# A change to a kernel

A Trainium2 kernel in Tile. Each change is traced through the code before it is run; then its result is given, and at the end why.

## The inputs

From the reference program:

~~~python
D_MODEL = 2048
BATCH = 1
SEQ = 256
DEPTH = 1
CHUNK = 64
N_BRANCH = 4
BRANCH = 512
CONV_W = 3
GLA_HEADS = 4
GLA_DK = 64
GLA_DV = 128
GLA_KEY = GLA_HEADS * GLA_DK
GLA_LOW_RANK = 16
GLA_LOGIT_NORM = 16.0
DIFF_HEADS = 4
DIFF_D = 64
Q_BLOCK = 128
RWKV_HEADS = 8
RWKV_HD = 64
RWKV_DECAY_LORA = 96
RWKV_AAA_LORA = 96
RWKV_MV_LORA = 64
RWKV_GATE_LORA = 256
D_FF = -(-8 * D_MODEL // (3 * 256)) * 256
RMS_EPS = 1e-6
HEAD_EPS = 1e-5
RWKV_GN_EPS = 64e-5
NEG_INF = -1e30
CONV_SIZES = (BRANCH, BRANCH, BRANCH)
GLA_SIZES = (GLA_KEY, GLA_KEY, GLA_HEADS * GLA_DV, BRANCH, GLA_LOW_RANK)
DIFF_SIZES = (DIFF_HEADS * 2 * DIFF_D,) * 3
RWKV_SIZES = (BRANCH, BRANCH, BRANCH, RWKV_DECAY_LORA, RWKV_AAA_LORA, RWKV_GATE_LORA)
GATE_SIZE = N_BRANCH * D_MODEL
TOP_SIZES = (sum(CONV_SIZES), sum(GLA_SIZES), sum(DIFF_SIZES), sum(RWKV_SIZES), GATE_SIZE)
N_IN = sum(TOP_SIZES)
kernel_name = 'hybrid_chunk_causal_gated_merge'
_first_inputs = setup_inputs
~~~

The reference program's inputs, by name, type and shape:

~~~text
x: float32 [1, 256, 2048]
norm_mix_pre: float32 [1, 2048]
w_in: float32 [1, 2048, 14800]
conv_w: float32 [1, 3, 512]
gla_wa2: float32 [1, 16, 256]
gla_ba: float32 [1, 256]
gla_norm: float32 [1, 128]
diff_lq1: float32 [1, 64]
diff_lk1: float32 [1, 64]
diff_lq2: float32 [1, 64]
diff_lk2: float32 [1, 64]
diff_norm: float32 [1, 128]
rw_mu: float32 [1, 1984]
rw_w0: float32 [1, 512]
rw_w2: float32 [1, 96, 512]
rw_a0: float32 [1, 512]
rw_a2: float32 [1, 96, 512]
rw_g2: float32 [1, 256, 512]
rw_kk: float32 [1, 512]
rw_ka: float32 [1, 512]
rw_rk: float32 [1, 512]
rw_lnw: float32 [1, 512]
rw_lnb: float32 [1, 512]
rw_v0: float32 [0, 512]
rw_v1: float32 [0, 512, 64]
rw_v2: float32 [0, 64, 512]
w_branch: float32 [1, 4, 512, 2048]
w_out: float32 [1, 2048, 2048]
norm_mix_post: float32 [1, 2048]
norm_ffn_pre: float32 [1, 2048]
w_gate: float32 [1, 2048, 5632]
w_up: float32 [1, 2048, 5632]
w_down: float32 [1, 5632, 2048]
norm_ffn_post: float32 [1, 2048]
~~~

## The kernel

This version passes the check below. Parts that the changes do not touch are left out, as marked.

~~~python
import math
import numpy as np
import concourse.bass as bass
import concourse.tile as tile
from concourse import mybir
F32 = mybir.dt.float32
F32R = mybir.dt.float32r
I32 = mybir.dt.int32
AF = mybir.ActivationFunctionType
ALU = mybir.AluOpType
AX = mybir.AxisListType
PSUM = bass.MemoryType.PSUM
# ... lines 13 to 19 left out
CCOL = {}
# ... lines 21 to 23 left out
    CCOL[_k] = (_n, _w)
# ... lines 25 to 61 left out
def rwkv_mixer(e, Zr, Zk, Zv, Zl, wa, g2, out_hi, out_lo):
    tc, nc = e.tc, e.nc
    V, S, G, T = nc.vector, nc.scalar, nc.gpsimd, nc.tensor
    vec, ident = e.vec, e.ident
    def m4(name, shape=(128, 4, 256), dt=F32):
        return e.M.tile(list(shape), dt, tag="m4", name=name)
    def pair(name, shape):
        return [m4(name, shape) for _ in range(2)]
    def vc(k, i, p=128):
        o = VCOL[k][0] + i
        return vec[:p, o:o + 1]
# ... lines 73 to 76 left out
    for q, (n, Z) in enumerate((("l", Zl), ("k", Zk), ("r", Zr), ("v", Zv))):
        t = m4("zm_" + n)
        mo = {"r": 0, "k": 4, "v": 8, "l": 12}[n]
        if n == "l":
            parts = [(96, 0, 2), (128, 2, 4)]
        else:
            parts = [(128, 0, 4)]
        for p, a, b in parts:
            V.tensor_tensor(t[:p, a:b, :], Z[:p, a:b, 0:256], Z[:p, a:b, 1:257], op=ALU.subtract)
            for i in range(a, b):
                V.scalar_tensor_tensor(t[:p, i, :], t[:p, i, :], vc("mu", mo + i, p), Z[:p, i, 1:257],
                                       op0=ALU.mult, op1=ALU.add)
# ... lines 89 to 94 left out
    for ft in range(4):
        ps = e.ps()
        T.matmul(ps[:, 0:256], wa[:96, 0, ft * 128:(ft + 1) * 128], zl[:96, 0, :], start=True, stop=True)
        S.activation(LW[:, ft, :], ps[:, 0:256], AF.Tanh, bias=half[:, ft:ft + 1], scale=0.5)
    for ft in range(4):
        ps = e.ps()
        T.matmul(ps[:, 0:256], wa[:96, 1, ft * 128:(ft + 1) * 128], zl[:96, 1, :], start=True, stop=True)
        S.activation(A[:, ft, :], ps[:, 0:256], AF.Tanh, bias=half[:, 4 + ft:5 + ft], scale=0.5)
    for ft in range(4):
        ps = e.ps()
        for j in range(2):
            T.matmul(ps[:, 0:256], g2[:, j, ft * 128:(ft + 1) * 128], zl[:, 2 + j, :], start=j == 0, stop=j == 1)
        S.copy(Gt[:, ft, :], ps[:, 0:256])
    ch = 0.5 * math.exp(-0.5)
    V.tensor_scalar(LW, LW, -ch, -ch, op0=ALU.mult, op1=ALU.add)
    C = m4("C")
    for ft in range(4):
        V.tensor_tensor_scan(C[:, ft, :], e.reset, LW[:, ft, :], 0.0, op0=ALU.mult, op1=ALU.add)
    Pm = m4("Pm")
    G.tensor_tensor(Pm, C, LW, op=ALU.subtract)
# ... lines 115 to 118 left out
    S.activation(Pi, C, AF.Exp, scale=-1.0)
    Pc = e.M.tile([128, 4, 4], F32, tag="Pc", name="Pc")
    G.tensor_copy(Pc, P.rearrange("p f (c t) -> p f c t", t=64)[:, :, :, 63])
    KK = m4("KK")
    G.tensor_tensor(KK, zm["k"], vb("kk", 256), op=ALU.mult)
    sq = m4("sq")
    S.activation(sq, KK, AF.Square)
    ps = e.ps()
    rn = e.M.tile([128, 2, 8], F32, tag="rn", name="rn")
    for i in range(2):
        for ft in range(4):
            T.matmul(ps[:, i * 8:i * 8 + 8], sq[:, ft, i * 128:(i + 1) * 128], e.sel[:, ft, :], start=ft == 0, stop=ft == 3)
    V.tensor_scalar(rn, ps[:, 0:16].rearrange("p (i h) -> p i h", i=2), 1e-24, None, op0=ALU.max)
    G.tensor_tensor(rn, rn, e.mhalf.unsqueeze(2).to_broadcast([128, 2, 8]), op=ALU.pow)
# ... lines 133 to 135 left out
    for fp in range(2):
        ps = e.ps()
        pv = ps.rearrange("p (f t) -> p f t", f=2)
        for f in range(2):
            ft = 2 * fp + f
            for i in range(2):
                T.transpose(pv[:, f, i * 128:(i + 1) * 128], RR[:, i, ft * 128:(ft + 1) * 128], ident)
        V.tensor_tensor(KK[:, 2 * fp:2 * fp + 2, :], KK[:, 2 * fp:2 * fp + 2, :], pv, op=ALU.mult)
    KP = m4("KP")
    V.tensor_scalar(KP, A, 0.5, -0.5, op0=ALU.mult, op1=ALU.add)
    for ft in range(4):
        V.tensor_scalar(KP[:, ft, :], KP[:, ft, :], vc("ka", ft), 1.0, op0=ALU.mult, op1=ALU.add)
    V.tensor_tensor(KP, KP, zm["k"], op=ALU.mult)
    V.tensor_scalar(A, A, 0.5, 0.5, op0=ALU.mult, op1=ALU.add)
    V.tensor_tensor(A, A, KK, op=ALU.mult)
    RK = m4("RK")
    G.tensor_tensor(RK, zm["r"], KP, op=ALU.mult)
    G.tensor_tensor(RK, RK, vb("rk", 256), op=ALU.mult)
    BV = m4("BV")
    for fp in range(2):
        ps = e.ps()
# ... lines 157 to 160 left out
    for fp in range(2):
# ... lines 162 to 164 left out
        V.tensor_tensor(o3(KB, 0), v3(A), v3(Pi), op=ALU.mult)
        G.tensor_tensor(o3(KB, 1), v3(KP), v3(Pi), op=ALU.mult)
        G.tensor_tensor(o3(QA, 1), v3(zm["r"]), v3(P), op=ALU.mult)
# ... lines 168 to 172 left out
    for c in range(4):
        ps = e.ps()
        for ft in range(4):
            if c == 0:
                T.transpose(ps[0:64, ft * 128:(ft + 1) * 128], vz[:, ft, 0:64], ident)
            else:
                T.transpose(ps[:, ft * 128:(ft + 1) * 128], vz[:, ft, c * 64 - 64:c * 64 + 64], ident)
# ... lines 180 to 184 left out
    for c in range(4):
        t = m4("AM", (128, 4, 2, 128))
        for hh in range(2):
            ps = e.ps()
            sl = slice(64 * hh, 64 * hh + 64)
# ... lines 190 to 194 left out
    for c in range(4):
        ps = e.ps()
        for ft in range(4):
            T.transpose(ps[:, ft * 128:(ft + 1) * 128], kb(ft, c), ident)
# ... lines 199 to 208 left out
    G.memset(NN, 0.0)
    nf = NN.rearrange("p a b -> p (a b)")
    G.memset(nf[:, 0:1024:33], 1.0)
    for k in range(31, 0, -1):
        w = 32 - k
        G.tensor_tensor(tmp[:, 0:k, 0:w], D[:, 0:k, k:k + 1].to_broadcast([64, k, w]),
                        NN[:, k:k + 1, k:32].to_broadcast([64, k, w]), op=ALU.mult)
        G.tensor_tensor(NN[:, 0:k, k:32], NN[:, 0:k, k:32], tmp[:, 0:k, 0:w], op=ALU.add)
# ... lines 217 to 227 left out
    for hf in range(2):
        ms = slice(16 * hf, 16 * hf + 16)
        N = N2t[hf]
        G.memset(N[32:64, :, 0:32], 0.0)
        nc.gpsimd.dma_start(N[0:32, :, 0:32], nd[16 * hf:16 * hf + 16].rearrange("m s t -> s m t"))
        nc.gpsimd.dma_start(N[32:64, :, 32:64], nd[32 + 16 * hf:48 + 16 * hf].rearrange("m s t -> s m t"))
        Zt = m4("Zt", (32, 16, 32))
        ps = e.ps()
        for mm in range(16):
            m = hf * 16 + mm
            T.matmul(ps[0:32, mm * 32:(mm + 1) * 32], AM[m // 8][0:32, m % 8, 32:64], T1[:, m, :], start=True, stop=True)
        V.tensor_copy(Zt, ps[0:32].rearrange("p (m x) -> p m x", m=16))
        ps = e.ps()
        for mm in range(16):
            T.matmul(ps[0:32, mm * 32:(mm + 1) * 32], Zt[:, mm, :], N2[:, hf * 16 + mm, :], start=True, stop=True)
        V.tensor_copy(N[0:32, :, 32:64], ps[0:32].rearrange("p (m x) -> p m x", m=16))
    hp = e.tc.high_priority(offset=2 * e.boost)
    hp.__enter__()
    pf = [e.psl(), e.psl()]
    Sb = None
    for c in range(4):
# ... lines 249 to 256 left out
        X = e.M.tile([128, 8, 64], F32, tag="X", name="X", bufs=2)
        V.tensor_copy(X[0:64], p1[0:64].rearrange("p (h v) -> p h v", h=8))
        p2 = e.ps()
        for h in range(8):
            T.matmul(p2[0:64, h * 64:(h + 1) * 64], N2t[c // 2][:, (c % 2) * 8 + h, :], X[0:64, h, :], start=True, stop=True)
# ... lines 262 to 265 left out
        if c < 3:
# ... lines 267 to 270 left out
            MP = e.M.tile([128, 4, 128], F32, tag="MP", name="MP", bufs=1)
            G.tensor_tensor(MP, e.bones.unsqueeze(1).to_broadcast([128, 4, 128]), Pc[:, :, c:c + 1].to_broadcast([128, 4, 128]), op=ALU.mult)
            Sn = e.M.tile([128, 4, 128], F32, tag="Sb", name="Sb", bufs=2)
# ... lines 274 to 276 left out
            else:
                V.tensor_tensor(Sn, p3v, Sb, op=ALU.add)
# ... lines 279 to 282 left out
        O = X
        Oq = e.M.tile([128, 8, 64], F32, tag="Oq", name="Oq", bufs=1)
        st = e.M.tile([128, 2, 8], F32, tag="st", name="st", bufs=2)
        r = slice(64, 128)
        ov = p1[r].rearrange("p (h v) -> p h v", h=8)
        S.copy(O[r], ov)
        V.tensor_reduce(st[r, 0], O[r], axis=AX.X, op=ALU.add)
        V.tensor_scalar(st[r, 0], st[r, 0], 1.0 / 64, None, op0=ALU.mult)
        V.tensor_tensor(O[r], O[r], st[r, 0].unsqueeze(2).to_broadcast([64, 8, 64]), op=ALU.subtract)
        S.activation(Oq[r], O[r], AF.Square)
        V.tensor_reduce(st[r, 1], Oq[r], axis=AX.X, op=ALU.add)
        V.tensor_scalar(st[r, 1], st[r, 1], 1.0 / 64, 64e-5, op0=ALU.mult, op1=ALU.add)
        G.tensor_tensor(st[r, 1], st[r, 1], e.mhalf[64:128].to_broadcast([64, 8]), op=ALU.pow)
        V.tensor_tensor(O[r], O[r], st[r, 1].unsqueeze(2).to_broadcast([64, 8, 64]), op=ALU.mult)
        for ft in range(4):
            T.transpose(pf[ft // 2][:, (ft % 2) * 256 + c * 64:(ft % 2) * 256 + c * 64 + 64],
                        O[r, 2 * ft:2 * ft + 2, :].rearrange("p h v -> p (h v)"), ident[64:128, 64:128])
        if c < 3:
            hp = e.tc.high_priority(offset=2 * e.boost)
# ... lines 302 to 304 left out
    for ft in range(4):
        V.tensor_scalar(OF[:, ft, :], pf[ft // 2][:, (ft % 2) * 256:(ft % 2) * 256 + 256], vc("lnw", ft), vc("lnb", ft),
                        op0=ALU.mult, op1=ALU.add)
    G.tensor_tensor(OF, OF, BV, op=ALU.add)
    G.tensor_tensor(OF, OF, Gt, op=ALU.mult)
    S.copy(out_hi, OF)
    V.tensor_tensor(out_lo, OF, out_hi.bitcast(F32), op=ALU.subtract)
FMAX = 3.4028234663852886e38
def split_out(e, ps, gain, hi, lo):
    e.nc.scalar.activation(hi, ps, AF.Copy, scale=gain)
    e.nc.vector.scalar_tensor_tensor(lo, ps, gain, hi.bitcast(F32), op0=ALU.mult, op1=ALU.subtract)
def head_norm_out(e, po, i, mul, ot, scale4):
    nc = e.nc
    V, S = nc.vector, nc.scalar
    sq = e.T_.tile([128, 512], F32, tag="hsq", name="hsq")
    V.tensor_scalar(sq, po, 2.0 ** 64, -(2.0 ** 64), op0=ALU.min, op1=ALU.max)
    S.activation(sq, sq, AF.Square, scale=2.0 ** -8)
    st = e.T_.tile([128, 4], F32, tag="hst", name="hst", bufs=2)
    ok = e.T_.tile([128, 4], F32, tag="hok", name="hok", bufs=2)
    V.tensor_reduce(st, sq.rearrange("p (h x) -> p h x", h=4), axis=AX.X, op=ALU.add)
    top = FMAX * 2.0 ** -16
    V.tensor_scalar(ok, st, top, None, op0=ALU.is_le)
    V.tensor_scalar(st, st, top, 2.0 ** 16 * scale4 / 128.0, op0=ALU.min, op1=ALU.mult)
    V.tensor_scalar(st, st, scale4 * 1e-5, None, op0=ALU.add)
    e.nc.gpsimd.tensor_tensor(st, st, e.mhalf.to_broadcast([128, 4]), op=ALU.pow)
    V.tensor_tensor(st, st, ok, op=ALU.mult)
    for h in range(4):
        s = slice(h * 128, (h + 1) * 128)
# ... lines 333 to 336 left out
def to_features(e, ot, gain, hi, lo):
    T = e.nc.tensor
    for fp in range(2):
        ps = e.ps()
        for f in range(2):
            ft = 2 * fp + f
            for i in range(2):
                T.transpose(ps[:, f * 256 + i * 128:f * 256 + i * 128 + 128], ot[:, i, ft * 128:(ft + 1) * 128], e.ident)
        split_out(e, ps, gain, hi[:, 2 * fp:2 * fp + 2].rearrange("p f t -> p (f t)"),
                  lo[:, 2 * fp:2 * fp + 2].rearrange("p f t -> p (f t)"))
def gla_mixer(e, q, k, wl, v, g, wa2, out_hi, out_lo):
    nc = e.nc
    V, S, G, T = nc.vector, nc.scalar, nc.gpsimd, nc.tensor
    def m2(name):
        return e.M.tile([128, 2, 256], F32, tag="m2", name=name)
    o = VCOL["ba"][0]
    ps = e.ps()
# ... lines 354 to 356 left out
    for j in range(2):
        S.activation(x[:, j], ps[:, j * 256:(j + 1) * 256], AF.Abs, bias=e.vec[:, o + j:o + j + 1])
        V.tensor_scalar(la[:, j], ps[:, j * 256:(j + 1) * 256], e.vec[:, o + j:o + j + 1], 0.0, op0=ALU.add, op1=ALU.min)
    S.activation(x, x, AF.Exp, scale=-1.0)
    V.tensor_scalar(h, x, 2.0, None, op0=ALU.add)
    V.reciprocal(h, h)
    V.tensor_tensor(x, x, h, op=ALU.mult)
    V.tensor_tensor(s2, x, x, op=ALU.mult)
    V.tensor_scalar(h, s2, 1.0 / 17, None, op0=ALU.mult)
    for n in (15, 13, 11, 9, 7, 5, 3):
        V.scalar_tensor_tensor(h, h, 1.0 / n, s2, op0=ALU.add, op1=ALU.mult)
    V.scalar_tensor_tensor(x, h, 1.0, x, op0=ALU.add, op1=ALU.mult)
    V.tensor_scalar(la, la, 1.0 / 16, None, op0=ALU.mult)
    V.scalar_tensor_tensor(la, x, -0.125, la, op0=ALU.mult, op1=ALU.add)
    cum = m2("cum")
    for j in range(2):
        V.tensor_tensor_scan(cum[:, j], e.reset, la[:, j], 0.0, op0=ALU.mult, op1=ALU.add)
    scd = e.M.tile([128, 2, 2, 2, 128], F32, tag="m4", name="scd")
    scx = e.M.tile([128, 2, 2, 128], F32, tag="m2", name="scx")
    halves = (slice(0, 64), slice(64, 128))
    qk = m2("qk")
    G.tensor_tensor(qk, q, k, op=ALU.mult)
    ps = e.ps()
# ... lines 380 to 384 left out
    for hh in range(2):
        for i in range(2):
            for j in range(2):
                V.tensor_scalar(scd[:, hh, i, j], e.ident, dg[:, i, j, hh:hh + 1], None, op0=ALU.mult)
    for lv in range(6):
# ... lines 390 to 395 left out
        S.activation(d, d, AF.Exp, scale=-1.0)
        V.tensor_tensor(qe, q, d, op=ALU.mult)
        G.tensor_tensor(ke, k, d, op=ALU.mult)
        ps = e.ps2()
# ... lines 400 to 412 left out
    V.tensor_tensor(qe, q, eq, op=ALU.mult)
    V.tensor_tensor(ke, k, ek, op=ALU.mult)
    ps = e.ps2()
# ... lines 416 to 425 left out
    ps = e.ps2()
# ... lines 427 to 430 left out
    th = e.M.tile([128, 2, 512], F32, tag="m4", name="th")
    S.activation(th, g, AF.Sigmoid)
    G.tensor_tensor(th, th, g, op=ALU.mult)
    ot = e.M.tile([128, 2, 512], F32, tag="m4", name="ot")
    for i in range(2):
        po = e.ps()
        for hd in range(4):
            hs = slice(hd * 128, (hd + 1) * 128)
# ... lines 439 to 445 left out
def diff_mixer(e, q, k, v, lq, out_hi, out_lo):
    nc = e.nc
    V, S, G, T = nc.vector, nc.scalar, nc.gpsimd, nc.tensor
# ... lines 449 to 451 left out
    V.tensor_reduce(lam[:, 0:2], lp, axis=AX.X, op=ALU.add)
    S.activation(lam[:, 0:2], lam[:, 0:2], AF.Exp)
    V.tensor_tensor(lam[:, 2:3], lam[:, 0:1], lam[:, 1:2], op=ALU.subtract)
    V.tensor_scalar(lam[:, 2:3], lam[:, 2:3], LAMBDA_INIT, None, op0=ALU.add)
    ot = e.M.tile([128, 2, 512], F32, tag="m4", name="ot")
    for i in range(2):
        n = 128 * (i + 1)
        p = e.M.tile([128, 8, n], F32, tag="m8" if i else "m4", name="p")
        for hp in range(2):
            ps = e.ps2()
            for m in range(2):
                sl = slice(64 * m, 64 * m + 64)
                for f in range(2):
                    T.matmul(ps[:, m, f * n:(f + 1) * n], q[sl, 2 * hp + f, i * 128:(i + 1) * 128], k[sl, 2 * hp + f, 0:n], start=True, stop=True)
            for f in range(2):
                h = 2 * hp + f
                V.scalar_tensor_tensor(p[:, 2 * h:2 * h + 2], e.dist[:, i, 0:n].unsqueeze(1).to_broadcast([128, 2, n]), 4.0 ** -(h + 1),
                                       ps[:, :, f * n:(f + 1) * n], op0=ALU.mult, op1=ALU.add)
        st = e.T_.tile([128, 8], F32, tag="st8", name="st8", bufs=2)
        V.tensor_reduce(st, p, axis=AX.X, op=ALU.max)
        V.tensor_tensor(p, p, st.unsqueeze(2).to_broadcast([128, 8, n]), op=ALU.subtract)
        S.activation(p, p, AF.Exp)
        sm = e.T_.tile([128, 4, 2], F32, tag="sm8", name="sm8", bufs=2)
        V.tensor_reduce(sm.rearrange("p h m -> p (h m)"), p, axis=AX.X, op=ALU.add)
        V.reciprocal(sm, sm)
        V.tensor_scalar(sm[:, :, 1], sm[:, :, 1], lam[:, 2:3], None, op0=ALU.mult)
        pt = e.M.tile([128, i + 1, 4, 128], F32, tag="m4", name="pt")
# ... lines 479 to 481 left out
        for kt in range(i + 1):
            ps = e.ps()
            for h in range(4):
                T.transpose(ps[:, h * 128:(h + 1) * 128], p[:, 2 * h, kt * 128:(kt + 1) * 128], e.ident)
            S.copy(pt[:, kt].rearrange("p h t -> p (h t)"), ps)
        po = e.ps()
        for h in range(4):
            for kt in range(i + 1):
                T.matmul(po[:, h * 128:(h + 1) * 128], pt[:, kt, h], v[:, kt, h * 128:(h + 1) * 128], start=kt == 0, stop=kt == i)
# ... lines 491 to 493 left out
def conv_mixer(e, cu, b, rB, y, out_hi, out_lo):
    nc = e.nc
    V, S = nc.vector, nc.scalar
    o = VCOL["conv"][0]
    for ft in range(4):
        w = [e.vec[:, o + 4 * j + ft:o + 4 * j + ft + 1] for j in range(3)]
        V.tensor_scalar(y[:, ft], cu[:, ft, 0:256], w[0], None, op0=ALU.mult)
        V.scalar_tensor_tensor(y[:, ft], cu[:, ft, 1:257], w[1], y[:, ft], op0=ALU.mult, op1=ALU.add)
        V.scalar_tensor_tensor(y[:, ft], cu[:, ft, 2:258], w[2], y[:, ft], op0=ALU.mult, op1=ALU.add)
    for p in range(2):
        V.tensor_tensor(y[:, 2 * p:2 * p + 2], y[:, 2 * p:2 * p + 2], b[p], op=ALU.mult)
# ... lines 505 to 526 stand in the diff
    V, S, G, T = nc.vector, nc.scalar, nc.gpsimd, nc.tensor
    e = Env()
    e.tc, e.nc = tc, nc
    e.boost, e.mix, e.nraw, e.nhi = 200000, 100000, 4, 3
    mm = T.matmul
    with ExitStack() as ctx:
        base = ctx.enter_context(tc.tile_pool(name="base", bufs=1))
        ring = ctx.enter_context(tc.tile_pool(name="ring", bufs=1))
        hpool = ctx.enter_context(tc.tile_pool(name="hpool", bufs=1))
# ... lines 536 to 538 left out
        stream = Stream(e, ring)
        def bank():
            return mmp.tile([128, 512], F32, tag="mm", name="mm", bufs=4)
        vec = base.tile([128, NVEC], F32, name="vec")
        e.vec = vec
        half = base.tile([128, 8], F32, name="half")
        e.half = half
        ident = base.tile([128, 128], F32, name="ident")
        e.ident = ident
        e.mhalf = base.tile([128, 1], F32, name="mhalf")
        V.memset(e.mhalf, -0.5)
        S.copy(half[:, 0:1], e.mhalf)
        def vc(k, i):
            o = VCOL[k][0] + i
            return vec[:, o:o + 1]
# ... lines 554 to 565 stand in the diff
                            kt = 2 * c + k
                            ah, al = lhs(kt)
                            for i_ in range(2) if i is None else (i,):
                                ts = slice(i_ * 128, (i_ + 1) * 128)
                                mm(banks[i_], ah[:, ts], hi[:, k, :], start=kt == 0, stop=False)
# ... lines 571 to 581 stand in the diff
                        ps = banks[j // 2][:wd, (j % 2) * 256:(j % 2) * 256 + 256]
                        first, last = kt == 0 and j % 2 == 0, kt == 15
                        cs = slice(o, o + wd)
                        mm(ps, hi[:, k, cs], hT_hi[:, kt, :], start=first, stop=False, skip_group_check=True)
                        mm(ps, hi[:, k, cs], hT_lo[:, kt, :], start=False, stop=False, skip_group_check=True)
                        mm(ps, lo[:, k, cs], hT_hi[:, kt, :], start=False, stop=last, skip_group_check=True)
        def lhs_h(kt):
            return hT_hi[:, kt, :], hT_lo[:, kt, :]
        hT_hi = hpool.tile([128, 16, 256], F32R, tag="hT_hi", name="hT_hi")
# ... lines 591 to 627 stand in the diff
                rr = e.M.tile([128, 2, 128], F32, tag="m4", name="rr")
                for i in range(2):
                    V.tensor_copy(rr[:, i], rst[:, i:i + 1].to_broadcast([128, 128]))
                    T.transpose(ps[:, i * 128:(i + 1) * 128], rr[:, i], ident)
                V.tensor_copy(rB, ps[:, 0:256])
                V.tensor_tensor(rB2, rB, rB, op=ALU.mult)
        with ExitStack() as mctx:
# ... lines 635 to 638 left out
            def cc(k):
                a, w = CCOL[k]
# ... lines 641 to 648 left out
            e.T_ = mc
            e.ps = lambda: mps.tile([128, 512], F32, tag="ps", name="ps", bufs=2)
            def gt_tile():
                return PB.tile([128, 1032], F32, tag="gt", name="gt", bufs=3)
            def out_pair(tag):
                return [PB.tile([128, 4, 256], F32R, tag=tag, name="oT", bufs=2) for _ in range(2)]
# ... lines 655 to 667 stand in the diff
                            if first:
                                V.tensor_tensor(cs, gt[:, i], bk[i], op=ALU.mult)
                            else:
                                V.tensor_tensor(gt[:, i], gt[:, i], bk[i], op=ALU.mult)
                                G.tensor_tensor(cs, cs, gt[:, i], op=ALU.add)
                    if done:
# ... lines 674 to 677 left out
            with ExitStack() as rctx:
                R = rctx.enter_context(tc.tile_pool(name="R", bufs=1))
                pl = rctx.enter_context(tc.tile_pool(name="pl", bufs=1, space=PSUM))
                e.M = TagPool(R, {"m4": 16})
                e.psl = lambda: pl.tile([128, 512], F32, tag="psl", name="psl", bufs=2)
                Z = {}
                wa = e.M.tile([128, 2, 512], F32, tag="m4", name="wa")
                g2 = e.M.tile([128, 2, 512], F32, tag="m4", name="g2")
                with tc.high_priority(offset=3 * e.boost):
                    idle = e.M.tile([128, 256], F32, tag="m4", name="idle")
                    V.memset(idle, 0.0)
                    ps = e.ps()
                    for _ in range(8):
                        mm(ps[:, 0:256], idle[:, 0:128], idle, start=True, stop=True)
# ... lines 692 to 697 stand in the diff
                            for dst, src in tables.get((q, kc), ()):
                                nc.sync.dma_start(dst, src)
                    return f
# ... lines 701 to 713 stand in the diff
                        V.tensor_scalar(half, vec[:, o:o + 8], 0.5, None, op0=ALU.mult)
                        V.tensor_tensor(z[:96, 0:2, 1:257], two(bk[0])[:96], rb2(rB, slice(0, 96)), op=ALU.mult)
# ... lines 716 to 722 stand in the diff
                with tc.high_priority(offset=e.mix):
                    rwkv_mixer(e, Z["r"], Z["k"], Z["v"], Z["l"], wa, g2, *oT_rwkv)
            oT = out_pair("oA")
            ct = gt_tile()[:, 0:1024].rearrange("p (f t) -> p f t", f=4)
            cu = gt_tile().rearrange("p (f t) -> p f t", f=4)
# ... lines 728 to 742 stand in the diff
                P = sctx.enter_context(tc.tile_pool(name="S1", bufs=1))
                p2 = sctx.enter_context(tc.tile_pool(name="p2", bufs=1, space=PSUM))
                e.ps2 = lambda: p2.tile([128, 2, 512], F32, tag="ps2", name="ps2", bufs=1)
                e.M = TagPool(P, {"m4": 5, "m2": 13})
                oT = out_pair("oA")
# ... lines 748 to 761 stand in the diff
                gla_mixer(e, q, k, glw, vg[0], vg[1], wa2, *oT)
            oT_gla = oT
            gates_and_branch(3, oT_rwkv, False)
            with ExitStack() as sctx:
                P = sctx.enter_context(tc.tile_pool(name="S2", bufs=1))
                p2 = sctx.enter_context(tc.tile_pool(name="p2", bufs=1, space=PSUM))
                e.ps2 = lambda: p2.tile([128, 2, 512], F32, tag="ps2", name="ps2", bufs=1)
                e.M = TagPool(P, {"m4": 6, "m8": 1})
                oT = out_pair("oR")
                qk = []
# ... lines 772 to 784 stand in the diff
            L = mctx.enter_context(tc.tile_pool(name="L", bufs=1))
            tp = mctx.enter_context(tc.tile_pool(name="tp", bufs=1, space=PSUM))
            mT_hi = L.tile([128, 16, 256], F32R, name="mT_hi")
            mT_lo = L.tile([128, 16, 256], F32R, name="mT_lo")
            xs = L.tile([128, 2, 2048], F32, name="xs")
            gain = L.tile([128, 2048], F32, name="gain")
            mg = L.tile([128, 2, 2048], F32, name="mg")
            sq = L.tile([128, 512], F32, name="sq", bufs=1)
# ... lines 793 to 796 left out
            def merged(g):
                with tc.high_priority(offset=e.boost):
                    for kp in (2 * g, 2 * g + 1):
                        ps = tbank[kp % 2]().rearrange("p (k t) -> p k t", k=2)
                        for k in range(2):
                            for i in range(2):
                                T.transpose(ps[:, k, i * 128:(i + 1) * 128], acc[:, i, (2 * kp + k) * 128:(2 * kp + k + 1) * 128], ident)
                        hi = mT_hi[:, 2 * kp:2 * kp + 2]
                        S.copy(hi, ps)
                        V.tensor_tensor(mT_lo[:, 2 * kp:2 * kp + 2], ps, hi.bitcast(F32), op=ALU.subtract)
            gates_and_branch(1, oT_gla, False)
            nc.gpsimd.dma_start(xs, xr)
            nc.gpsimd.dma_start(gain, post_mix.unsqueeze(0).to_broadcast([128, 2048]))
# ... lines 810 to 816 stand in the diff
                        S.activation(sq, bk[i], AF.Square, accum_out=ssq[:, i, g:g + 1])
                        V.tensor_tensor(mg[:, i, cs], bk[i], gain[:, cs], op=ALU.mult)
            x2 = acc
            h2_hi = hpool.tile([128, 16, 256], F32R, tag="hT_hi", name="h2_hi")
            h2_lo = hpool.tile([128, 16, 256], F32R, tag="hT_lo", name="h2_lo")
            def residual(g, i, pool):
                cs = slice(g * 512, (g + 1) * 512)
                if pool:
                    S.activation(x2[:, i, cs], mg[:, i, cs], AF.Copy, scale=s1c[:, i:i + 1])
                    G.tensor_tensor(x2[:, i, cs], x2[:, i, cs], xs[:, i, cs], op=ALU.add)
                else:
                    V.scalar_tensor_tensor(x2[:, i, cs], mg[:, i, cs], (s1c if g else s1)[:, i:i + 1], xs[:, i, cs], op0=ALU.mult, op1=ALU.add)
            with tc.high_priority(offset=2 * e.boost):
                for i in range(2):
                    with tc.high_priority(offset=2 * e.boost):
                        V.tensor_reduce(s1[:, i:i + 1], ssq[:, i], axis=AX.X, op=ALU.add)
# ... lines 833 to 835 left out
                    for k in range(4):
                        T.transpose(ps[:, k], x2[:, i, k * 128:(k + 1) * 128], ident)
                    for k in range(4):
                        ts = slice(i * 128, (i + 1) * 128)
                        split_out(e, ps[:, k], vc("ffn", k), h2_hi[:, k, ts], h2_lo[:, k, ts])
            with tc.high_priority(offset=e.boost):
                V.tensor_copy(s1c, s1)
                for g in range(1, 4):
                    residual(g, 0, True)
                    residual(g, 1, g == 3)
                    for kp in (2 * g, 2 * g + 1):
                        ps = tbank[kp % 2]().rearrange("p (k t) -> p k t", k=2)
                        for i in range(2):
                            for k in range(2):
                                T.transpose(ps[:, k, i * 128:(i + 1) * 128], x2[:, i, (2 * kp + k) * 128:(2 * kp + k + 1) * 128], ident)
                        for k in range(2):
                            kt = 2 * kp + k
                            split_out(e, ps[:, k], vc("ffn", kt), h2_hi[:, kt], h2_lo[:, kt])
            r2 = base.tile([128, 2, 2], F32, name="r2")
            for i in range(2):
                for g in range(4):
                    S.activation(xs[:, 1, 1536:2048], x2[:, i, g * 512:(g + 1) * 512], AF.Square, accum_out=ssq[:, i, g:g + 1])
                V.tensor_reduce(r2[:, i, 0:1], ssq[:, i], axis=AX.X, op=ALU.add)
            rms(r2[:, :, 0], 2048.0, 1e-6)
            V.tensor_tensor(r2[:, :, 1], r2[:, :, 0], r2[:, :, 0], op=ALU.mult)
        with ExitStack() as fctx:
            F = fctx.enter_context(tc.tile_pool(name="F", bufs=1))
            aT = F.tile([128, 44, 256], F32, name="aT")
            gain = F.tile([128, 2048], F32, name="gain2")
            nc.gpsimd.dma_start(gain, post_ffn.unsqueeze(0).to_broadcast([128, 2048]))
            with tc.tile_pool(name="tq", bufs=1, space=PSUM) as tq:
                for g in range(11):
# ... lines 868 to 878 stand in the diff
                        ps = tq.tile([128, 2, 256], F32, tag="tq", name="tq", bufs=4)
                        for k in range(2):
                            for i in range(2):
                                T.transpose(ps[:, k, i * 128:(i + 1) * 128], sg[:, i, (2 * kp + k) * 128:(2 * kp + k + 1) * 128], ident)
                        S.copy(aT[:, 4 * g + 2 * kp:4 * g + 2 * kp + 2], ps)
            wd = fctx.enter_context(tc.tile_pool(name="wd", bufs=1, space=PSUM))
            fg = F.tile([128, 2, 2048], F32, name="fg")
            sq = F.tile([128, 512], F32, name="sqf", bufs=2)
            ssq = F.tile([128, 2, 4], F32, name="ssqf")
            s1 = F.tile([128, 2], F32, name="s1f")
            for hf in range(2):
                bk = [[(bank() if j == 0 else wd.tile([128, 512], F32, tag="wd", name="wd", bufs=4)) for i in range(2)] for j in range(2)]
                def activations(kc):
                    ah = F.tile([128, 2, 256], F32R, tag="ah", name="ah", bufs=3)
                    al = F.tile([128, 2, 256], F32R, tag="al", name="al", bufs=3)
                    S.copy(ah, aT[:, 2 * kc:2 * kc + 2])
# ... lines 895 to 901 stand in the diff
                    for k in range(2):
                        kt = 2 * kc + k
                        mm(bk[j][i], ah[:, k, ts], hi[:, k, :], start=kt == 0, stop=False)
                        mm(bk[j][i], ah[:, k, ts], lo[:, k, :], start=False, stop=False)
                        mm(bk[j][i], al[:, k, ts], hi[:, k, :], start=False, stop=kt == 43)
                last = 20 if hf == 1 else 22
                for kc in range(last):
                    a = activations(kc)
                    for j in range(2):
                        ch = chunk(kc, j)
                        for i in range(2):
                            products(kc, a, ch, j, i)
                if hf == 1:
                    wide = [hpool.tile([128, 16, 256], F32R, tag=t, name="wl").rearrange("p (c k x) n -> p c k (x n)", c=4, k=2)
                            for t in ("hT_hi", "hT_lo")]
                    al_, ch_ = {}, {}
                    for kc in (20, 21):
                        al_[kc] = activations(kc)
                        for j in range(2):
                            ch_[kc, j] = chunk(kc, j, [t[:, 2 * (kc - 20) + j] for t in wide])
                    for i in range(2):
                        for j in range(2):
                            for kc in (20, 21):
                                products(kc, al_[kc], ch_[kc, j], j, i)
                for i in range(2):
                    for j in range(2):
                        g = 2 * hf + j
                        cs = slice(g * 512, (g + 1) * 512)
                        S.activation(sq, bk[j][i], AF.Square, accum_out=ssq[:, i, g:g + 1])
                        V.tensor_tensor(fg[:, i, cs], bk[j][i], gain[:, cs], op=ALU.mult)
            outr = out.rearrange("(i p) d -> p i d", p=128)
            for i in range(2):
                with tc.high_priority(offset=e.boost):
                    V.tensor_reduce(s1[:, i:i + 1], ssq[:, i], axis=AX.X, op=ALU.add)
                    rms(s1[:, i:i + 1], 2048.0, 1e-6)
                for g in range(4):
                    cs = slice(g * 512, (g + 1) * 512)
                    if g == 1:
                        S.activation(fg[:, i, cs], fg[:, i, cs], AF.Copy, scale=s1[:, i:i + 1])
                        G.tensor_tensor(fg[:, i, cs], fg[:, i, cs], x2[:, i, cs], op=ALU.add)
                    else:
                        V.scalar_tensor_tensor(fg[:, i, cs], fg[:, i, cs], s1[:, i:i + 1], x2[:, i, cs], op0=ALU.mult, op1=ALU.add)
                    (nc.sync, nc.scalar)[g % 2].dma_start(outr[:, i, cs], fg[:, i, cs])
class TagPool:
    def __init__(self, pool, bufs):
        self.pool, self.bufs = pool, bufs
    def tile(self, shape, dt, tag, name, bufs=None):
        return self.pool.tile(shape, dt, tag=tag, name=name, bufs=self.bufs.get(tag, bufs or 1))
def vec_table(a):
    v = np.zeros((128, NVEC), np.float32)
    def put(k, x):
        o, w = VCOL[k]
        v[:, o:o + w] = x.reshape(w, 128).T
    mu = a["rw_mu"][0]
    mp = np.zeros((16, 128), np.float32)
    mp[:12] = mu[:1536].reshape(12, 128)
    mp[12, :96] = mu[1536:1632]
    mp[13, :96] = mu[1632:1728]
    mp[14:] = mu[1728:].reshape(2, 128)
    put("mu", mp)
    for k, n in (("w0", "rw_w0"), ("a0", "rw_a0"), ("kk", "rw_kk"), ("ka", "rw_ka"), ("rk", "rw_rk"), ("lnw", "rw_lnw"),
                 ("lnb", "rw_lnb"), ("ba", "gla_ba"), ("gnorm", "gla_norm"), ("dnorm", "diff_norm"),
# ... lines 964 to 973 stand in the diff
        "vec": vec_table(a), "cst": const_table(), "lev": level_table(),
    }
def kernel(**inputs):
    import concourse.bacc as _bacc
    from concourse.bass_utils import run_bass_kernel_spmd as _run
    nc = _bacc.Bacc("TRN2", target_bir_lowering=False, num_devices=1)
    arrays, args = {}, []
    for name, a in device_inputs({k: np.asarray(v) for k, v in inputs.items()}).items():
        a = np.ascontiguousarray(a)
        arrays[f"in_{name}_dram"] = a
        args.append(nc.dram_tensor(f"in_{name}_dram", a.shape, mybir.dt.from_np(a.dtype), kind="ExternalInput").ap())
    args.append(nc.dram_tensor("out_0_dram", (256, 2048), F32, kind="ExternalOutput").ap())
    with tile.TileContext(nc, schedule_with_timeline_sim=True) as tc:
        hybrid_kernel(tc, *args)
    r = _run(nc, [arrays], core_ids=[0])
    return r.results[0]["out_0_dram"].reshape(1, 256, 2048)
~~~

## The check

Each version is built for the chip and then run in the instruction-level simulator with its race detector on. The run must end, and the outputs must be finite and agree with the reference within bounds. A version can fail by a data race, a semaphore race, a deadlock, NaN or inf, wrong values, a read of memory that it has not written, or a refusal by the build. The simulator fills memory that was never written with NaN and refuses most reads of bytes that still belong to an earlier tile. Tile gives a tile its slot at its first write; tiles of one tag take their slots in the order in which the code first writes them, while other ready work may be reordered; a deadlock over slots is found when the kernel is built.

## Change 1, to the kernel above

~~~diff
--- before.py
+++ after.py
@@ -505,22 +505,20 @@
         V.tensor_tensor(y[:, 2 * p:2 * p + 2], y[:, 2 * p:2 * p + 2], rB.unsqueeze(1).to_broadcast([128, 2, 256]), op=ALU.mult)
     S.copy(out_hi, y)
     V.tensor_tensor(out_lo, y, out_hi.bitcast(F32), op=ALU.subtract)
+COL = {"c0": 0, "c1": 1, "c2": 2, "gqk": 3, "gv": 4, "dq": 6, "dv": 8, "rr": 9, "rk": 10, "rv": 11, "gate": 12}
 class Stream:
     def __init__(self, e, ring):
         self.e, self.ring = e, ring
-    def chunk(self, parts, w, into=None):
+    def chunk(self, ap, w=512, into=None):
         e, nc = self.e, self.e.nc
         with e.tc.high_priority(offset=e.boost):
             raw = self.ring.tile([128, 2, 512], F32, tag="raw", name="raw", bufs=e.nraw)
-            for c, ap in parts:
-                nc.sync.dma_start(raw[:, :, c:c + ap.shape[2]], ap)
+            nc.sync.dma_start(raw[:, :, :w], ap)
             hi, lo = into or [self.ring.tile([128, 2, 512], F32R, tag=t, name=t, bufs=e.nhi) for t in ("hi", "lo")]
             nc.scalar.copy(hi[:, :, :w], raw[:, :, :w])
             nc.vector.tensor_tensor(lo[:, :, :w], raw[:, :, :w], hi[:, :, :w].bitcast(F32), op=ALU.subtract)
         return hi, lo
-def rows(w, k0, c0, width):
-    return w[k0:k0 + 256, c0:c0 + width].rearrange("(k p) n -> p k n", p=128)
-def hybrid_kernel(tc, x, w_in, w_branch, w_out, w_gate, w_up, w_down, post_mix, post_ffn, wa2_d, w2_d, a2_d, g2_d, lq_d,
+def hybrid_kernel(tc, x, xt, w_l, w_in, w_branch, w_out, w_gate, w_up, w_down, post_mix, post_ffn, wa2_d, w2_d, a2_d, g2_d, lq_d,
                   vec_d, cst_d, lev_d, out):
     from contextlib import ExitStack
     nc = tc.nc
@@ -554,12 +552,11 @@
         def rms(ssum, n, eps):
             V.tensor_scalar(ssum, ssum, 1.0 / n, eps, op0=ALU.mult, op1=ALU.add)
             G.tensor_tensor(ssum, ssum, e.mhalf.to_broadcast(list(ssum.shape)), op=ALU.pow)
-        def gemm_tok(w, lhs, k_rows, c0, banks, pairs=()):
-            nk = k_rows // 128
+        def gemm_tok(w, lhs, nk, banks, pairs=()):
             kc = 0
             while kc < nk // 2:
                 run = [kc, kc + 1] if kc in pairs else [kc]
-                ch = [stream.chunk([(0, rows(w, c * 256, c0, 512))], 512) for c in run]
+                ch = [stream.chunk(w(c)) for c in run]
                 for i in range(2) if len(run) > 1 else (None,):
                     for c, (hi, lo) in zip(run, ch):
                         for k in range(2):
@@ -571,11 +568,13 @@
                                 mm(banks[i_], ah[:, ts], lo[:, k, :], start=False, stop=False)
                                 mm(banks[i_], al[:, ts], hi[:, k, :], start=False, stop=kt == nk - 1)
                 kc += len(run)
-        def gemm_feat(parts, w, tiles, banks, before=None):
+        def columns(w, g):
+            return lambda kc: w[kc, g]
+        def gemm_feat(src, w, tiles, banks, before=None):
             for kc in range(8):
                 if before:
                     before(kc)
-                hi, lo = stream.chunk([(c, rows(w_in, kc * 256, c0, wd)) for c, c0, wd in parts], w)
+                hi, lo = stream.chunk(src(kc), w)
                 for k in range(2):
                     kt = 2 * kc + k
                     for j, (o, wd) in enumerate(tiles):
@@ -591,37 +590,37 @@
         hT_lo = hpool.tile([128, 16, 256], F32R, tag="hT_lo", name="hT_lo")
         acc = accp.tile([128, 2, 2048], F32, name="acc")
         xr = x.rearrange("(i p) d -> p i d", p=128)
-        ssx = base.tile([128, 2, 4], F32, name="ssx")
+        ones = base.tile([128, 1], F32, name="ones")
+        V.memset(ones, 1.0)
         rst = base.tile([128, 2], F32, name="rst")
         rB = base.tile([128, 256], F32, name="rB")
         rB2 = base.tile([128, 256], F32, name="rB2")
         rb2 = lambda t, p=slice(0, 128): t[p].unsqueeze(1).to_broadcast([p.stop - p.start, 2, 256])
+        xT = acc.rearrange("p i (k t) -> p (i k) t", t=256)
         def x_piece(q):
             with tc.high_priority(offset=e.boost * (1 if q else 2)):
                 if q == 0:
-                    nc.sync.dma_start(ident, cst_d[:, CCOL["ident"][0]:CCOL["ident"][0] + 128])
+                    nc.sync.dma_start(xT[:, 0:2], xt[:, 0:2])
                     nc.sync.dma_start(vec, vec_d)
-                    for c in (0, 256):
-                        nc.sync.dma_start(acc[:, :, c:c + 256], xr[:, :, c:c + 256])
+                    nc.sync.dma_start(xT[:, 2:4], xt[:, 2:4])
                 else:
-                    cs = slice(q * 512, (q + 1) * 512)
-                    nc.sync.dma_start(acc[:, :, cs], xr[:, :, cs])
-                for j in range(2):
-                    ps = (e.psl if j else e.ps)().rearrange("p (k t) -> p k t", k=2)
-                    for k in range(2):
-                        kt = 4 * q + 2 * j + k
-                        for i in range(2):
-                            T.transpose(ps[:, k, i * 128:(i + 1) * 128], acc[:, i, kt * 128:(kt + 1) * 128], ident)
-                    for k in range(2):
-                        kt = 4 * q + 2 * j + k
-                        split_out(e, ps[:, k], vc("pre", kt), hT_hi[:, kt], hT_lo[:, kt])
+                    nc.sync.dma_start(xT[:, 4 * q:4 * q + 4], xt[:, 4 * q:4 * q + 4])
+                for kt in range(4 * q, 4 * q + 4):
+                    split_out(e, xT[:, kt], vc("pre", kt), hT_hi[:, kt], hT_lo[:, kt])
         def x_norm():
             with tc.high_priority(offset=e.mix):
+                sq = [e.M.tile([128, 4, 256], F32, tag="m4", name="sqx") for _ in range(2)]
                 for q in range(4):
-                    for i in range(2):
-                        sq = e.M.tile([128, 512], F32, tag="m4", name="sqx")
-                        S.activation(sq, acc[:, i, q * 512:(q + 1) * 512], AF.Square, accum_out=ssx[:, i, q:q + 1])
-                V.tensor_reduce(rst, ssx, axis=AX.X, op=ALU.add)
+                    t = sq[min(q, 1)]
+                    G.tensor_tensor(t, xT[:, 4 * q:4 * q + 4], xT[:, 4 * q:4 * q + 4], op=ALU.mult)
+                    if q:
+                        G.tensor_tensor(sq[0], sq[0], t, op=ALU.add)
+                for n in (2, 1):
+                    G.tensor_tensor(sq[0][:, 0:n], sq[0][:, 0:n], sq[0][:, n:2 * n], op=ALU.add)
+                ps = e.ps()
+                for i in range(2):
+                    mm(ps[:, i:i + 1], sq[0][:, 0, i * 128:(i + 1) * 128], ones, start=True, stop=True)
+                V.tensor_copy(rst, ps[:, 0:2])
                 V.tensor_scalar(rst, rst, 1.0 / 2048.0, 1e-6, op0=ALU.mult, op1=ALU.add)
                 G.tensor_tensor(rst, rst, e.mhalf.to_broadcast([128, 2]), op=ALU.pow)
                 ps = e.ps()
@@ -655,13 +654,13 @@
             def gates_and_branch(n, oT, first, done=None):
                 for g in range(4):
                     bk = [bank(), bank()]
-                    gemm_tok(w_in, lhs_h, 2048, 6608 + n * 2048 + g * 512, bk)
+                    gemm_tok(columns(w_in, COL["gate"] + 4 * n + g), lhs_h, 16, bk)
                     gt = gt_tile()[:, 0:1024].rearrange("p (i n) -> p i n", i=2)
                     with tc.high_priority(offset=e.boost):
                         for i in range(2):
                             S.activation(gt[:, i], bk[i], AF.Sigmoid, scale=rst[:, i:i + 1])
                     bk = [bank(), bank()]
-                    gemm_tok(w_branch[n], lambda kt: (oT[0][:, kt], oT[1][:, kt]), 512, g * 512, bk)
+                    gemm_tok(columns(w_branch[n], g), lambda kt: (oT[0][:, kt], oT[1][:, kt]), 4, bk)
                     with tc.high_priority(offset=e.boost):
                         for i in range(2):
                             cs = acc[:, i, g * 512:(g + 1) * 512]
@@ -692,6 +691,9 @@
                 def first_x(kc):
                     for q in {0: (0,), 1: (1,), 3: (2,), 5: (3,)}.get(kc, ()):
                         x_piece(q)
+                    if kc == 7:
+                        with tc.high_priority(offset=e.boost):
+                            nc.sync.dma_start(ident, cst_d[:, CCOL["ident"][0]:CCOL["ident"][0] + 128])
                 def then_tables(q):
                     def f(kc):
                         with tc.high_priority(offset=e.boost):
@@ -701,13 +703,13 @@
                 tables = {("k", 1): [(wa[:96, 0], w2_d), (wa[:96, 1], a2_d)], ("k", 4): [(g2, g2_d.rearrange("(j p) n -> p j n", p=128))],
                           ("r", 0): [(cst, cst_d[:, 128:])], ("r", 4): [(wa2[96:112], wa2_d)],
                           ("v", 0): [(lq, lq_d.unsqueeze(0).to_broadcast([128, 4, 64]))], ("v", 4): [(lev32, lev_d)]}
-                for q, c0 in (("l", 6160), ("k", 5136), ("r", 4624), ("v", 5648)):
+                for q, c0 in (("l", None), ("k", COL["rk"]), ("r", COL["rr"]), ("v", COL["rv"])):
                     z = e.M.tile([128, 4, 257], F32, tag="m4", name="Z")
                     Z[q] = z
                     G.memset(z[:, :, 0:1], 0.0)
                     bk = [bank(), bank()]
                     if q == "l":
-                        gemm_feat([(0, 6160, 96), (96, 3072, 16), (112, 6256, 352)], 464,
+                        gemm_feat(lambda kc: w_l[kc], 464,
                                   [(0, 112), (112, 96), (208, 128), (336, 128)], bk, before=first_x)
                         x_norm()
                         o = VCOL["w0"][0]
@@ -716,7 +718,7 @@
                         V.tensor_tensor(glw[96:112], bk[0][96:112, 0:256], rB[96:112], op=ALU.mult)
                         V.tensor_tensor(z[:, 2:4, 1:257], two(bk[1]), rb2(rB), op=ALU.mult)
                     else:
-                        gemm_feat([(0, c0, 512)], 512, [(128 * j, 128) for j in range(4)], bk, before=then_tables(q))
+                        gemm_feat(columns(w_in, c0), 512, [(128 * j, 128) for j in range(4)], bk, before=then_tables(q))
                         for p in range(2):
                             V.tensor_tensor(z[:, 2 * p:2 * p + 2, 1:257], two(bk[p]), rb2(rB), op=ALU.mult)
                 V.tensor_copy(e.lev, lev32)
@@ -728,15 +730,15 @@
             G.memset(cu[:, :, 0:2], 0.0)
             bk = [bank(), bank()]
             ctiles = [(128 * j, 128) for j in range(4)]
-            gemm_feat([(0, 512, 512)], 512, ctiles, bk)
+            gemm_feat(columns(w_in, COL["c1"]), 512, ctiles, bk)
             for p in range(2):
                 V.tensor_tensor(ct[:, 2 * p:2 * p + 2], two(bk[p]), rb2(rB2), op=ALU.mult)
             bk = [bank(), bank()]
-            gemm_feat([(0, 1024, 512)], 512, ctiles, bk)
+            gemm_feat(columns(w_in, COL["c2"]), 512, ctiles, bk)
             for p in range(2):
                 V.tensor_tensor(cu[:, 2 * p:2 * p + 2, 2:258], ct[:, 2 * p:2 * p + 2], two(bk[p]), op=ALU.mult)
             bk = [bank(), bank()]
-            gemm_feat([(0, 0, 512)], 512, ctiles, bk)
+            gemm_feat(columns(w_in, COL["c0"]), 512, ctiles, bk)
             conv_mixer(e, cu, [two(b) for b in bk], rB, ct, *oT)
             gates_and_branch(0, oT, True)
             with ExitStack() as sctx:
@@ -748,14 +750,14 @@
                 q = e.M.tile([128, 2, 256], F32, tag="m2", name="q")
                 k = e.M.tile([128, 2, 256], F32, tag="m2", name="k")
                 bk = [bank(), bank()]
-                gemm_feat([(0, 1536, 512)], 512, ctiles, bk)
+                gemm_feat(columns(w_in, COL["gqk"]), 512, ctiles, bk)
                 V.scalar_tensor_tensor(q, two(bk[0]), 0.125, rb2(rB), op0=ALU.mult, op1=ALU.mult)
                 V.tensor_tensor(k, two(bk[1]), rb2(rB), op=ALU.mult)
                 vg = []
                 for c in range(2):
                     t = e.M.tile([128, 2, 512], F32, tag="m4", name="vg")
                     bk = [bank(), bank()]
-                    gemm_tok(w_in, lhs_h, 2048, 2048 + 512 * c, bk)
+                    gemm_tok(columns(w_in, COL["gv"] + c), lhs_h, 16, bk)
                     for i in range(2):
                         S.activation(t[:, i], bk[i], AF.Copy, scale=rst[:, i:i + 1])
                     vg.append(t)
@@ -772,13 +774,13 @@
                 for c in range(2):
                     t = e.M.tile([128, 4, 256], F32, tag="m4", name="qk")
                     bk = [bank(), bank()]
-                    gemm_feat([(0, 3088 + 512 * c, 512)], 512, ctiles, bk)
+                    gemm_feat(columns(w_in, COL["dq"] + c), 512, ctiles, bk)
                     for p in range(2):
                         V.scalar_tensor_tensor(t[:, 2 * p:2 * p + 2], two(bk[p]), 0.125 if c == 0 else 1.0, rb2(rB), op0=ALU.mult, op1=ALU.mult)
                     qk.append(t)
                 v = e.M.tile([128, 2, 512], F32, tag="m4", name="v")
                 bk = [bank(), bank()]
-                gemm_tok(w_in, lhs_h, 2048, 4112, bk)
+                gemm_tok(columns(w_in, COL["dv"]), lhs_h, 16, bk)
                 for i in range(2):
                     S.activation(v[:, i], bk[i], AF.Copy, scale=rst[:, i:i + 1])
                 diff_mixer(e, qk[0], qk[1], v, lq, *oT)
@@ -810,7 +812,7 @@
             gates_and_branch(2, oT, False, merged)
             for g in range(4):
                 bk = [bank(), bank()]
-                gemm_tok(w_out, lambda kt: (mT_hi[:, kt], mT_lo[:, kt]), 2048, g * 512, bk, (6,) if g == 3 else ())
+                gemm_tok(columns(w_out, g), lambda kt: (mT_hi[:, kt], mT_lo[:, kt]), 16, bk, (6,) if g == 3 else ())
                 cs = slice(g * 512, (g + 1) * 512)
                 with tc.high_priority(offset=(3 if g == 3 else 0) * e.boost):
                     for i in range(2):
@@ -868,11 +870,11 @@
                     bg, bu = [bank(), bank()], [bank(), bank()]
                     lhs2 = lambda kt: (h2_hi[:, kt], h2_lo[:, kt])
                     sg = F.tile([128, 2, 512], F32, tag="sg", name="sg", bufs=2)
-                    gemm_tok(w_gate, lhs2, 2048, g * 512, bg, (0,) if g == 0 else ())
+                    gemm_tok(columns(w_gate, g), lhs2, 16, bg, (0,) if g == 0 else ())
                     for i in range(2):
                         S.activation(sg[:, i], bg[i], AF.Sigmoid, scale=r2[:, i, 0:1])
                         V.scalar_tensor_tensor(sg[:, i], bg[i], r2[:, i, 1:2], sg[:, i], op0=ALU.mult, op1=ALU.mult)
-                    gemm_tok(w_up, lhs2, 2048, g * 512, bu)
+                    gemm_tok(columns(w_up, g), lhs2, 16, bu)
                     for i in range(2):
                         V.tensor_tensor(sg[:, i], sg[:, i], bu[i], op=ALU.mult)
                     for kp in range(2):
@@ -895,7 +897,7 @@
                     V.tensor_tensor(al, aT[:, 2 * kc:2 * kc + 2], ah.bitcast(F32), op=ALU.subtract)
                     return ah, al
                 def chunk(kc, j, into=None):
-                    return stream.chunk([(0, rows(w_down, kc * 256, hf * 1024 + j * 512, 512))], 512, into)
+                    return stream.chunk(w_down[kc, 2 * hf + j], 512, into)
                 def products(kc, a, ch, j, i):
                     (ah, al), (hi, lo) = a, ch
                     ts = slice(i * 128, (i + 1) * 128)
@@ -964,10 +966,17 @@
                  ("pre", "norm_mix_pre"), ("ffn", "norm_ffn_pre"), ("conv", "conv_w")):
         put(k, a[n][0])
     return v
+def chunks(w, n=512):
+    k = w.shape[0]
+    return w.reshape(k // 256, 2, 128, -1, n).transpose(0, 3, 2, 1, 4)
 def device_inputs(a):
+    x, wi = a["x"][0], a["w_in"][0]
     return {
-        "x": a["x"][0], "w_in": a["w_in"][0], "w_branch": a["w_branch"][0], "w_out": a["w_out"][0],
-        "w_gate": a["w_gate"][0], "w_up": a["w_up"][0], "w_down": a["w_down"][0],
+        "x": x, "xt": x.T.reshape(16, 128, 256).transpose(1, 0, 2),
+        "w_l": chunks(np.concatenate([wi[:, 6160:6256], wi[:, 3072:3088], wi[:, 6256:6608]], 1), 464)[:, 0],
+        "w_in": chunks(np.concatenate([wi[:, :3072], wi[:, 3088:6160], wi[:, 6608:]], 1)),
+        "w_branch": np.stack([chunks(w) for w in a["w_branch"][0]]), "w_out": chunks(a["w_out"][0]),
+        "w_gate": chunks(a["w_gate"][0]), "w_up": chunks(a["w_up"][0]), "w_down": chunks(a["w_down"][0]),
         "post_mix": a["norm_mix_post"][0], "post_ffn": a["norm_ffn_post"][0],
         "wa2": a["gla_wa2"][0], "w2": a["rw_w2"][0], "a2": a["rw_a2"][0], "g2": a["rw_g2"][0],
         "lq": np.stack([a["diff_" + n][0] for n in ("lq1", "lk1", "lq2", "lk2")]),
~~~

### Trace

1. The hunks in order.
- `COL` names 512-column groups; `chunk` loads `raw[:, :, :w]` with one DMA (tags raw, hi, lo); `rows` goes; arguments `xt`, `w_l` are added.
- `gemm_tok` takes `nk` and a callable.
- `columns` gives `w[kc, g]`; `gemm_feat` takes `src`.
- `ssx` goes; `ones` and the view `xT` of `acc` arrive; `x_piece` loads `xt` and splits from SBUF, without transposes or `ps`/`psl` banks; `x_norm` uses two m4 tiles, GpSimd squares and two one-column matmuls into a `ps` bank.
- Gate and branch calls are re-indexed.
- The `ident` load moves to `kc == 7`.
- The rwkv, conv, gla, diff, out, gate, up and down calls are re-indexed.
- `chunks` and `device_inputs` re-lay the host arrays.

2. Argument order. `kernel` appends arguments in dict order: x, xt, w_l, w_in, w_branch, w_out, w_gate, w_up, w_down, post_mix and onward. The signature reads `x, xt, w_l, w_in, w_branch, w_out, ...`, the same order.

3. Does `chunks` reproduce `rows`? After `reshape(k // 256, 2, 128, -1, n)`, element (kc, k, p, g, n) is row 256kc+128k+p, column g·n_width+n. `transpose(0, 3, 2, 1, 4)` yields (kc, g, p, k, n). So `w[kc, g]` has shape [128, 2, 512] and equals the old `(k p) n -> p k n` view. `np.ascontiguousarray` in `kernel` makes the layout real. For `w_l`, kc and `[:, 0]` leave [128, 2, 464], matching `raw[:, :, :464]`.

4. Column arithmetic. Section starts are 0, 1536, 3088, 4624, 6608, and N_IN is 14800. The concatenation holds 3072 + 3072 + 8192 = 14336 columns, 28 groups.
- Groups 0 to 5 are old columns 0 to 3071: c0 0, c1 512, c2 1024, gqk 1536, gv 2048 and gv+1 2560.
- Group 6 starts at 3088: dq 3088, dq+1 3600, dv 4112, rr 4624, rk 5136, rv 5648, ending at 6160.
- Group 12 starts at 6608. 12+4n+g gives 6608+2048n+512g; n=3, g=3 is group 27, the last.

Each agrees with the replaced constant. `w_l` joins 96+16+352 = 464 columns at offsets 0, 96, 112, as the old parts did.

5. Trip counts. 2048/128 = 16, and 512/128 = 4. `w_branch[n]` is (2, 4, 128, 2, 512), with kc 0..1. `w_gate` has 5632/512 = 11 groups for g 0..10. `w_down` is (22, 4, ...): kc reaches 21, and 2hf+j gives column 1024hf+512j, maximum group 3. All indices stay in range.

6. Layout of `xT`. `acc` is [128, 2, 2048]; with t=256, k=8, and i steps 2048 = 8·256, so `(i k)` merges into 16 rows of 256. `xt[p, kt, t]` = x[t, 128kt+p], the content the old transposes put in PSUM. Piece 0 writes rows 0:2 and 2:4; pieces 1, 2, 3 write 4:8, 8:12, 12:16. All 16 rows are written once.

7. Is `hT[kt]` written before its matmul? Pieces come at kc 0, 1, 3, 5. kc=0 needs kt 0,1 (piece 0); kc=2 needs 4,5 (piece 1); kc=4 needs 8,9 (piece 2); kc=6 needs 12,13 (piece 3); kc=7 needs 14,15. `before(kc)` precedes each chunk, so every write is traced first. The `vec` DMA is traced before `vc("pre", kt)` is read. `split_out` now reads fp32 SBUF on ScalarE and VectorE; its inputs and pointer scalar all start at partition 0.

8. Does anything read `ident` before its moved load? The removed block held the early transposes and the waits of those transposes on the `ident` and `acc` DMAs. The warm-up uses `idle` only. `gemm_feat` has no `ident` operand. The first printed reader is `T.transpose(..., rr[:, i], ident)` in `x_norm`, called after `gemm_feat` returns, hence after `kc == 7`. Lines 635 to 638, 641 to 648 and 674 to 677 are left out; apart from the body of `if done:`, which is traced only when `gates_and_branch` is called, the old load also sat after them in trace order, so they cannot have read `ident` validly.

9. The sum in `x_norm`. q=0 writes `sq[0]`. q=1, 2, 3 each write `sq[1]` and add it into `sq[0]`. n=2 folds rows 2:4 into 0:2; n=1 folds row 1 into row 0. Inputs and outputs overlap only exactly. Row 0 then holds, for each (p, t), the sum over 16 kt. The Trainium skill, "GPSIMD Engine Reference", warns that consecutive Pool instructions are no barrier between cores when one reads partitions another wrote. Here every operand covers partitions 0 to 127 unshifted, all in SBUF, so each core rereads its own partitions, and the tile dependencies order the rest.

10. The one-column matmuls. lhsT is `sq[0][:, 0, 128i:128i+128]`, K=128, M=128; rhs `ones` is [128, 1]; output `ps[:, i:i + 1]` is the sum over p for token 128i+m. That is the layout of `rst[:, i]`. Does the second `start=True` destroy column 0? The Trainium skill, "PSUM — Partial Sum Buffer", states that a first matmul clears the written-bits of the bank, not the data. Nothing accumulates on column 0 afterwards, and `V.tensor_copy(rst, ps[:, 0:2])` reads only the two written columns. Both matmuls use the full array, so no two row tiles share the bank. Operands are F32, not F32R, and start at 4-byte offsets; a bank allows up to 512 columns. On a lower limit for the column count the Trainium skill does not say. `V.memset(ones, 1.0)` is traced before the read.

11. Slots. Tag m4 has 16 slots. Live at `x_norm`: `wa` and `g2` are unwritten until the "k" pass, `idle` is done after the warm-up, `z` is held, then `sq[0]`, `sq[1]`, `rr`. That is at most five. The change needs two `sqx` tiles in place of eight, and both are released inside `x_norm`. Tag `ps` has two slots: the warm-up tile, the sum tile, released by the copy into `rst`, then the transpose tile. `rr` depends on `rst`, which follows that release. `psl` is now first written in `rwkv_mixer`, two tiles for two slots. No wait cycle forms.

12. Reuse of `acc`. Did later code need token-major x in `acc`? `gates_and_branch(0, oT, True)` runs `V.tensor_tensor(cs, gt[:, i], bk[i], op=ALU.mult)`, an overwrite of all four column groups for both i. The residual reads `xs`, loaded from `xr`, which is kept. The overwrite depends on `rst` through the sigmoid scale, and `rst` depends on every GpSimd read of `xT`; the bank results depend on `hT`. Since `xT` is a view of the same tile, that write is also tracked against those reads.

13. Space shrinks by `ssx` and grows by `ones`; no sum is needed. The new DMAs on SP are plain F32 copies with runs of 1856 bytes or more.

14. Weighing. No step led to a fault. Indices, layouts and trip counts match the replaced constants. The riskiest new accesses are the `ident` read in `x_norm`, closed by `if kc == 7:` inside the preceding `gemm_feat`, and the pair of one-column matmuls, closed by `start=True, stop=True` on disjoint columns. The forecast is a pass, with a build refusal of the one-column fp32 matmul as the residual risk.

Verdict before the run: it passes the check (chance of passing: 85 in 100).

### Result

The version passed the check.

## Why change 1 passed

A near version read memory that it had not written, or went out of bounds:

~~~text
RuntimeError: Attempt to read data for sbuf tensor ident_74 (id: 8) accessed memory that's uninitialized
~~~

From that version to this one:

~~~diff
--- before.py
+++ after.py
@@ -692,4 +692,7 @@
                     for q in {0: (0,), 1: (1,), 3: (2,), 5: (3,)}.get(kc, ()):
                         x_piece(q)
+                    if kc == 7:
+                        with tc.high_priority(offset=e.boost):
+                            nc.sync.dma_start(ident, cst_d[:, CCOL["ident"][0]:CCOL["ident"][0] + 128])
                 def then_tables(q):
                     def f(kc):
@@ -698,6 +701,5 @@
                                 nc.sync.dma_start(dst, src)
                     return f
-                tables = {("k", 0): [(ident, cst_d[:, CCOL["ident"][0]:CCOL["ident"][0] + 128])],
-                          ("k", 1): [(wa[:96, 0], w2_d), (wa[:96, 1], a2_d)], ("k", 4): [(g2, g2_d.rearrange("(j p) n -> p j n", p=128))],
+                tables = {("k", 1): [(wa[:96, 0], w2_d), (wa[:96, 1], a2_d)], ("k", 4): [(g2, g2_d.rearrange("(j p) n -> p j n", p=128))],
                           ("r", 0): [(cst, cst_d[:, 128:])], ("r", 4): [(wa2[96:112], wa2_d)],
                           ("v", 0): [(lq, lq_d.unsqueeze(0).to_broadcast([128, 4, 64]))], ("v", 4): [(lev32, lev_d)]}
~~~

The easiest place to break was the moved load of `ident`. The change takes that DMA out of `x_piece(0)`, so another write must be traced before the first reader. The first printed reader is `T.transpose(ps[:, i * 128:(i + 1) * 128], rr[:, i], ident)` in `x_norm`. `x_norm()` is called in the "l" pass, the first of `("l", None), ("k", ...), ("r", ...), ("v", ...)`, directly after `gemm_feat(..., before=first_x)`.

The rule comes from the code's order: a read depends only on writes traced before it. The line `if kc == 7:` in `first_x` runs on the last trip of `for kc in range(8)`, so the `dma_start(ident, ...)` is traced before `x_norm`, and the transpose waits for it.

The near version put the load in `tables` under `("k", 0)`. That entry is issued by `then_tables("k")`, in the second pass, after `x_norm` has been traced. A read of `ident` then has no earlier writer, which is what the message reports for `ident_74`. The message names no instruction; that transpose is the only reader of `ident` traced between the two places of the load. On a chip that read would take whatever SBUF held, and `rB` would be wrong (not run).

The trace in hindsight. The forecast was right. Step 8 decided it: it found the transpose in `x_norm` and closed it with `kc == 7`.

Step 11's "That is at most five" holds as a bound: `z`, `sq[0]`, `sq[1]` and `rr` make four m4 tiles, five with `idle`.

Step 8 judged left-out lines without their text ("they cannot have read `ident` validly"), from the place of the old load in a version that passed. Step 11's "`psl` is now first written in `rwkv_mixer`" also rests on printed lines alone.

The result settles that the build accepts the one-column F32 matmuls of step 10 and that no slot cycle forms. The simulator pass settles nothing about those matmuls on the chip (not run).

To carry over. When a constant's load is moved later to clear the start of a kernel, find the first instruction that reads the tile in trace order, following callbacks such as `before=` and helper calls such as `x_norm()`, and confirm that the load is traced before it.
